# A change to a kernel

A Trainium2 kernel in raw Bass. Each change is traced through the code before it is run; then its result is given, and at the end why.

## The inputs

From the reference program:

~~~python
D_MODEL = 1024
BATCH = 1
SEQ = 256
DEPTH = 2
N_EVEN = (DEPTH + 1) // 2
N_ODD = DEPTH // 2
EPS = 1e-6
GM_GROUPS = 4
GM_CH = D_MODEL // 8
GM_WIDTH = GM_GROUPS * GM_CH
GM_CHUNK = 128
POOL_WINDOWS = (2, 4, 8, 16)
POOL_GROUPS = len(POOL_WINDOWS)
POOL_CH = D_MODEL // 8
POOL_WIDTH = POOL_GROUPS * POOL_CH
POOL_MAXW = max(POOL_WINDOWS)
EVEN_IN = 2 * GM_WIDTH + POOL_WIDTH
EVEN_MIX = GM_WIDTH + POOL_WIDTH
DA_HEADS = D_MODEL // 128
DA_QK_DIM = 64
DA_V_DIM = 2 * DA_QK_DIM
DA_Q_WIDTH = DA_HEADS * 2 * DA_QK_DIM
DA_V_WIDTH = DA_HEADS * DA_V_DIM
ODD_IN = 2 * DA_Q_WIDTH + DA_V_WIDTH
Q_BLOCK = 128
ROPE_THETA = 10000.0
PEER_HEADS = 8
PEER_NKEYS = 128
PEER_EXPERTS = PEER_NKEYS * PEER_NKEYS
PEER_QDIM = 256
PEER_HALF = PEER_QDIM // 2
PEER_TOPK = 16
PEER_TOKEN_BLOCK = 128
DEPTH_2 = 1
N_MEM = 256
D_MIX = D_MODEL
HEAD_DIM = 64
RET_WIDTH = D_MIX // 2
RWKV_WIDTH = D_MIX - RET_WIDTH
RET_HEADS = RET_WIDTH // HEAD_DIM
RWKV_HEADS = RWKV_WIDTH // HEAD_DIM
def setup_inputs(seed=0):
    out = dict(first_inputs(seed))
    for name, value in second_inputs(seed + 1).items():
        if name != "x":
            out[name + "_2"] = value
    return out
def setup_inputs(seed=0):
    import zlib
    import numpy as np
    out = dict(_drawn_inputs(seed))
    spreads = {}
    factors = {'norm_mix': 3.981,
     'norm_ffn': 3.41,
     'ev_g_v': 8.0,
     'ev_b_s': 7.454,
     'ev_pool_scale': 6.049,
     'od_lam_q1': 8.0,
     'od_g_sub': 7.06,
     'ret_gn_w_2': 2.876,
     'ret_gn_b_2': 7.042,
     'rwkv_w_up_2': 8.0,
     'rwkv_a0_2': 3.865,
     'rwkv_a_up_2': 3.745,
     'rwkv_k_k_2': 3.352,
     'rwkv_k_a_2': 2.755,
     'rwkv_gn_w_2': 3.26,
     'rwkv_gn_b_2': 7.379,
     'norm_xattn_2': 8.0,
     'norm_mem_2': 7.089,
     'norm_mlp_2': 5.928}
    for name, (base, spread) in spreads.items():
        noise = np.random.default_rng([zlib.crc32(name.encode()), seed]).standard_normal(out[name].shape)
        drawn = base * np.exp(spread * noise) if base else spread * noise
        out[name] = __import__('jax').numpy.asarray(drawn.astype(out[name].dtype))
    for name, factor in factors.items():
        out[name] = (out[name] * factor).astype(out[name].dtype)
    return out
~~~

## The kernel

This version passes the check below. Parts that the changes do not touch are left out, as marked.

~~~python
import math
import numpy as np
import concourse.bass as bass
from concourse import mybir
F32 = mybir.dt.float32
F32R = mybir.dt.float32r
I32 = mybir.dt.int32
U32 = mybir.dt.uint32
ALU = mybir.AluOpType
ACT = mybir.ActivationFunctionType
AX_X = mybir.AxisListType.X
P = 128
D = 1024
KB = D // P
T = 256
TT = T // P
BANK = 512
RING = 4
HEADS, TOPK, KEYS = 8, 16, 128
# ... lines 20 to 29 left out
def shape_constants():
# ... lines 31 to 61 left out
    attn_mask = np.concatenate([diag, np.zeros((P, P), np.float32), diag], axis=1)
# ... lines 63 to 75 left out
    before = (s < t) & chunk_same
# ... lines 77 to 87 left out
        self.sem = nc.alloc_semaphore(name)
# ... lines 89 to 93 left out
class Chain:
    def __init__(self, signal, engine):
        self.steps, self.engine, self.n = signal, engine, 0
    def __call__(self, instruction):
        self.n += 1
        instruction.then_inc(self.steps.sem, 1)
        self.engine.wait_ge(self.steps.sem, self.steps.at(self.n))
# ... lines 101 to 125 left out
class Core:
    def __init__(self, nc, dram):
# ... lines 128 to 151 left out
        self.work = sb("work", [P, 512])
        self.squares = sb("squares", [P, 2, T])
        self.kept = sb("kept", [P, 16 * T])
        self.kv = view(self.kept, 0, 16, T)
        self.later = view(self.kept, 0, 2, D)
        self.mem = view(self.kept, 0, KB, T)
        self.silu = self.kept[:, 2 * D:3 * D]
        self.gates = view(self.kept, 3 * D, RING, P)
        self.table = [nc.dram_tensor(f"gate_table{layer}", (P * P * P, 1), F32, kind="Internal").ap() for layer in range(2)]
        self.const = sb("const", [P, dram["resident"].shape[1]])
        self.cols = sb("cols", [P, dram["cols"].shape[1]])
        self.mod = sb("mod", [P, 2, 48])
        self.gain = sb("gain", [P, 4, KB])
        self.trig = sb("trig", [P, 4, T])
        self.pick = Picks(sb, self.kept[:, 3 * D + RING * P:4 * D].rearrange("p (t a b) -> p t a b", t=TT, a=TOPK))
# ... lines 167 to 171 left out
    def sig(self, name):
        if name not in self.flags:
            self.flags[name] = Signal(self.nc, name)
        return self.flags[name]
# ... lines 176 to 178 left out
    def col(self, name, n=None):
        a, b = COLS[name]
        return self.cols[:, a:b] if n is None else self.cols[:, a + n:a + n + 1]
    def keep_warm(self, count, bank=7):
        for _ in range(count):
            self.nc.tensor.matmul(self.bank[bank][:], self.c("zeros"), self.const[:, 0:BANK], start=True, stop=True)
# ... lines 185 to 252 left out
    def sum_squares(self, pe):
# ... lines 254 to 256 left out
        self.nc.tensor.matmul(sums, self.c("ones"), self.work[:, T:2 * T], start=True, stop=False)
# ... lines 258 to 261 left out
    def take_root(self, act, root):
        summed, logged = self.sig("square_sums"), self.sig("root_logged")
        act.wait_ge(summed.sem, summed.at(1))
        self.nc.scalar.activation(root, self.bank[4][:, 0:T], ACT.Ln, bias=self.c("eps"), scale=1.0 / D).then_inc(logged.sem, 1)
        act.wait_ge(logged.sem, logged.at(1))
        return self.nc.scalar.activation(root, root, ACT.Exp, scale=-0.5)
# ... lines 268 to 270 left out
    def square_apart(self, act, parts, src, n, ready=None):
        squared = self.sig("squared")
        if ready is not None:
# ... lines 274 to 304 left out
    def product(self, out, slot, rhs, k, start, stop):
        high, low = self.high[:, slot, k * P:(k + 1) * P], self.low[:, slot, k * P:(k + 1) * P]
        skip = not (start or stop)
        mm = None
# ... lines 309 to 315 stand in the diff
        multiplied, rounded, lowered = sig("norm_scaled"), sig("norm_rounded"), sig("norm_lowered")
        seg, k = self.take_segment()
        following = self.segments[k + 1] if (squares is not None or aside_act is not None) and k + 1 < len(self.segments) else None
        blocks = seg.count // groups
        per_turn = RING * groups
        scaled = view(self.arena, 0, KB, T)
        with nc.Block() as block:
            @block.sync
            def _(sp):
                for dst, name in loads:
                    sp.dma_start(dst, self.dram[name]).then_inc(loaded.sem, 16)
                self.stream(sp, seg, k)
                if loads:
                    sp.wait_ge(loaded.sem, loaded.at(16 * len(loads)))
            @block.tensor
            def _(pe):
                def begin(turn, b, g):
                    slot = (b * groups + g) % RING
                    if g == 0:
                        pe.wait_ge(free.sem, turn * RING + free.at(b + 1 - RING))
                    pe.wait_ge(sig(f"low{slot}_ready").sem,
                               turn * groups + ((b * groups + g) // RING + seg.first // RING + 1))
                    return slot
                def part(b, g, slot, c):
                    x = (rhs_high[:, g * KB + c, :], rhs_low[:, g * KB + c, :])
                    mm = self.product(self.bank[b][:, 0:T], slot, x, c, g + c == 0, g == groups - 1 and c == KB - 1)
                    if c == KB - 1:
                        mm.then_inc(used.sem, 1)
                def tiles(turn, only=range(RING)):
                    for b in only:
                        for g in range(groups):
# ... lines 347 to 349 left out
                if norm is None:
                    with pe.Fori(0, blocks // RING) as turn:
                        tiles(turn)
                else:
# ... lines 354 to 363 left out
                    if blocks > RING:
                        with pe.Fori(1, blocks // RING) as turn:
                            tiles(turn)
                if squares is not None:
                    self.sum_squares(pe)
                    self.keep_warm(ROOT_IDLE)
            def take_out(eng):
                def finish(i, t):
                    b = t // groups
                    eng.wait_ge(used.sem, i * per_turn + (seg.first + RING + t + 1))
                    take(i * RING + b, self.bank[b][:, 0:T]).then_inc(free.sem, 1)
# ... lines 375 to 380 left out
            written_out = norm is not None or squares is not None or aside is not None
            @block.scalar
            def _(act):
                finish, make = take_out(act) if engine == "scalar" else nothing, make_high(act)
                if not written_out:
                    self.paced(act, seg, per_turn, RING - 1, make, finish, groups, prepared=True)
                    return
                if squares is not None:
                    self.prepare_root()
                if norm is not None:
                    shift = norm[2]
                    for c in range(KB):
                        act.wait_ge(multiplied.sem, multiplied.at(c + 1))
# ... lines 394 to 399 stand in the diff
                    if done:
                        finish(n // per_turn, n % per_turn)
                    if squares is not None and done and last:
                        self.square(act, squares, n // groups, free if squares is self.x else None)
                    if n + RING - 1 < seg.count:
                        make(n // per_turn, n % per_turn + RING - 1)
                    elif following:
                        self.make_high(act, following, 0, n + RING - 1 - seg.count)
# ... lines 408 to 413 stand in the diff
            def _(dve):
                finish, make = take_out(dve) if engine == "vector" else nothing, make_low(dve)
                if not written_out:
                    self.paced(dve, seg, per_turn, RING - 1, make, finish, groups, prepared=True)
                    return
                if norm is not None:
                    src, gain, shift, by = norm
                    def low(c):
                        dve.wait_ge(rounded.sem, rounded.at(c + 1))
                        high = self.h_high[:, c, :].bitcast(F32)
                        if shift is None:
# ... lines 425 to 429 left out
                    for c in range(KB):
                        nc.vector.scalar_tensor_tensor(out=scaled[:, c, :], in0=src[:, c, :], scalar=gain[:, c:c + 1], in1=by,
# ... lines 432 to 435 left out
                steps = iter(()) if aside is None else aside(dve)
                for n in range(seg.count):
                    done = (n + 1) % groups == 0
                    if done:
                        if squares is not None and n // groups >= 2:
                            self.add_square(dve, n // groups - 1)
# ... lines 442 to 444 left out
                    elif following:
                        self.make_low(dve, following, 0, n + RING - 1 - seg.count)
                    for _ in range(per_tile):
                        next(steps, None)
                for _ in steps:
                    pass
        if squares is not None:
            self.close_root()
        if norm is not None:
            for s in (multiplied, rounded, lowered):
                s.close(KB)
        free.close(blocks)
        loaded.close(16 * len(loads))
    def copy_to(self, dst, func=ACT.Identity, offset=0):
        return lambda n, bank: self.nc.scalar.activation(dst[:, n + offset, :], bank, func)
    def add_to_x(self, gate=None):
        def fn(n, bank):
            x = self.x[:, n, :]
            if gate is None:
                return self.nc.vector.tensor_tensor(x, bank, x, ALU.add)
            return self.nc.vector.scalar_tensor_tensor(out=x, in0=bank, scalar=gate(n), in1=x, op0=ALU.mult, op1=ALU.add)
        return fn
# ... lines 467 to 470 left out
        eng.wait_ge(loaded.sem, loaded.at(16 * len(pairs)))
        return 16 * len(pairs)
# ... lines 473 to 479 stand in the diff
    if n < EARLY_MODS:
        n = (n - FIRST_MODS) % 16
        return core.arena[:, (16 + n) * D:(17 + n) * D]
    return core.later[:, n % 2, :]
def load_modulations(core, sp, q):
    first = FIRST_MODS + 4 * q
    buffer = core.arena[:, (16 + 4 * (q % 4)) * D:(20 + 4 * (q % 4)) * D].rearrange("p (n c) -> p n c", n=4)
    tiles = core.dram["ada_first"][first:first + 4].rearrange("n p c -> p n c")
    sp.dma_start(buffer, tiles).then_inc(core.sig(f"mod_chunk{q}_loaded").sem, 16)
def modulations(core, dve, blocks):
    nc, sig = core.nc, core.sig
    step, weighed = sig("mod_step"), sig("mod_weighed")
    link = Chain(step, dve)
    mod = core.mod[:].rearrange("p l n -> p (l n)")
    def biased(first, last):
        part = mod[:, first:last]
        link(nc.vector.tensor_tensor(part, part, core.col("ada_b")[:, first:last], ALU.add))
    def gain(layer, which, name):
        scale = core.mod[:, layer, (3 * which + 1) * KB:(3 * which + 2) * KB]
        link(nc.vector.scalar_tensor_tensor(out=core.gain[:, 2 * layer + which, :], in0=scale, scalar=1.0,
                                            in1=core.col(f"{name}{layer}"), op0=ALU.add, op1=ALU.mult))
    for n in blocks:
        if n < FIRST_MODS:
            dve.wait_ge(sig(f"mod{n}_loaded").sem, 16)
        elif n < EARLY_MODS:
            dve.wait_ge(sig(f"mod_chunk{(n - FIRST_MODS) // 4}_loaded").sem, 16)
        else:
            dve.wait_ge(sig(f"mod_slot{n % 2}_loaded").sem, 16 * ((n - EARLY_MODS) // 2 + 1))
        block = modulation_block(core, n)
        i = nc.vector.scalar_tensor_tensor(out=block, in0=block, scalar=1.0, in1=core.silu[:], op0=ALU.mult, op1=ALU.mult,
# ... lines 510 to 515 stand in the diff
            biased(0, 2 * KB)
            gain(0, 0, "norm_mix")
        elif n == 3 * KB - 1:
            biased(2 * KB, 3 * KB)
# ... lines 520 to 528 stand in the diff
def load_later_modulation(core, eng, n):
    if n >= 2 * MODS:
        return
    i = n - EARLY_MODS
    if i >= 2:
        eng.wait_ge(core.sig("mod_weighed").sem, i - 1)
    eng.dma_start(modulation_block(core, n), core.dram["ada_later"][i]).then_inc(core.sig(f"mod_slot{n % 2}_loaded").sem, 16)
CLEARINGS = 4
def clear_table(core, eng, layer):
    cleared, zeros = core.sig("table_cleared"), core.later[:, 0, :].unsqueeze(1).to_broadcast([P, P * P // D // CLEARINGS, D])
    table = core.table[layer].rearrange("(p c n w) o -> c p n (w o)", p=P, c=CLEARINGS, w=D)
    eng.wait_ge(core.sig("zeros_made").sem, layer + 1)
    for c in range(CLEARINGS):
        eng.dma_start(table[c], zeros).then_inc(cleared.sem, 16)
class MemoryProjection:
    def __init__(self, core):
        self.core = core
        self.seg, k = core.take_segment()
        self.following = core.segments[k + 1]
        self.used, self.kept = core.sig("tiles_used"), core.sig("memory_kept")
# ... lines 549 to 560 left out
    def lows(self, eng, *tiles):
        for n in tiles:
            self.low(eng, n)
            yield
    def bank(self, n):
        return self.core.bank[6 + n % 2][:, 0:T]
    def multiply(self, pe, *tiles):
        core = self.core
        for n in tiles:
            core.wait_turn(pe, self.seg, n // RING, n % RING)
            if n >= 2:
                pe.wait_ge(self.kept.sem, self.kept.at(n - 1))
# ... lines 573 to 575 left out
    def wait_kept(self, pe, n):
        pe.wait_ge(self.kept.sem, self.kept.at(n + 1))
    def keep(self, act, *tiles):
        core = self.core
        for n in tiles:
            act.wait_ge(self.used.sem, self.seg.first + RING + n + 1)
            core.nc.scalar.activation(core.kv[:, n, :], self.bank(n), ACT.Identity).then_inc(self.kept.sem, 1)
def setup(core):
    nc, sig = core.nc, core.sig
    row_loaded, cols_loaded, tables = sig("row_loaded"), sig("cols_loaded"), sig("tables_loaded")
    silu_kept = sig("silu_kept")
    with nc.Block() as block:
        @block.sync
        def _(sp):
            def load_first(n):
                sp.dma_start(modulation_block(core, n), core.dram["ada_first"][n]).then_inc(sig(f"mod{n}_loaded").sem, 16)
# ... lines 592 to 601 left out
        def _(act):
# ... lines 603 to 611 left out
            for k in range(KB):
                core.square_apart(act, view(core.scratch, 0, KB, T), core.x, k)
            core.take_root(act, core.work[:, 0:T])
            core.first_parts(act, "high")
        @block.gpsimd
        def _(pool):
            nc.gpsimd.memset(core.later[:, 0, :], 0.0).then_inc(sig("zeros_made").sem, 1)
        @block.tensor
        def _(pe):
            pe.wait_ge(tables.sem, 16)
            core.sum_parts(pe, view(core.scratch, 0, KB, T))
            core.keep_warm(12)
        @block.vector
        def _(dve):
# ... lines 626 to 629 left out
            for n, _ in enumerate(modulations(core, dve, range(0, FIRST_MODS))):
# ... lines 631 to 634 left out
def angle_parts(core):
    A = core.arena
    return (A[:, 8192:8192 + 2 * T].bitcast(I32), view(A, 8704, 2, T), A[:, 9216:9216 + T], view(A, 9472, 4, T))
def angles(core, dve, loads):
# ... lines 639 to 641 left out
    dve.wait_ge(loaded.sem, loaded.at(16 * loads))
    link(nc.vector.tensor_copy(pos_f, pos.rearrange("p (n t) -> p n t", n=2)))
    for which, freq in enumerate(("inv_freq_a", "inv_freq_b")):
        for quarter in range(2):
            out = angle[:, 2 * which + quarter, :]
            link(nc.vector.tensor_scalar(out, pos_f[:, which, :], core.c(freq), None, ALU.mult))
            yield
            link(nc.vector.tensor_scalar(turns, out, 1.0 / (2 * math.pi), 0.25 * quarter, ALU.mult, ALU.add))
            yield
            link(nc.vector.tensor_scalar(turns, turns, ROUND, None, ALU.add))
            yield
            link(nc.vector.tensor_scalar(turns, turns, ROUND, None, ALU.subtract))
            yield
# ... lines 655 to 657 left out
            for part in (high, mid, low):
                link(nc.vector.scalar_tensor_tensor(out=out, in0=turns, scalar=-part, in1=out,
                                                    op0=ALU.mult, op1=ALU.add))
                yield
            if quarter:
                link(nc.vector.tensor_scalar(out, out, math.pi / 2, None, ALU.add))
                yield
            link(nc.vector.tensor_scalar(out, out, 3.1415925, -3.1415925, ALU.min, ALU.max))
            yield
# ... lines 667 to 672 left out
def token_major(core, jobs, aside=None):
    nc, sig = core.nc, core.sig
    turned, kept = sig("turned"), sig("turned_kept")
    groups = []
    for src, dst in jobs:
        blocks = src.shape[1]
# ... lines 679 to 681 left out
    with nc.Block() as block:
        @block.tensor
        def _(pe):
            for n, (src, dst, t, b) in enumerate(groups):
                if n >= 4:
                    pe.wait_ge(kept.sem, kept.at(n - 3))
                transposes(core, pe, [src[:, b + i, t * P:(t + 1) * P] for i in range(4)], [core.bank[n % 4]], turned)
        @block.scalar
        def _(act):
            for n, (src, dst, t, b) in enumerate(groups):
                act.wait_ge(turned.sem, turned.at(n + 1))
                nc.scalar.activation(dst[:, t, b * P:(b + 4) * P], core.bank[n % 4][:], ACT.Identity).then_inc(kept.sem, 1)
# ... lines 694 to 700 left out
def even_mixer(core):
    nc, sig, A = core.nc, core.sig, core.arena
    proj = view(A, 2048, 12, T)
# ... lines 704 to 706 left out
    centred, squares, tokens = view(A, 5120, 4, T), view(A, 6144, 4, T), view(A, 7168, 2, 4 * P)
# ... lines 708 to 710 left out
    mask, cat = A[:, 13952:14080], view(A, 14336, 8, T)
# ... lines 712 to 716 left out
    root = core.work[:, 0:T]
    with nc.Block() as block:
# ... lines 719 to 737 left out
        def _(act):
# ... lines 739 to 742 left out
            nc.scalar.activation(root, var, ACT.Sqrt, bias=core.c("eps"), scale=1.0 / 512).then_inc(rooted.sem, 1)
# ... lines 744 to 773 left out
    token_major(core, [(centred, tokens)], aside=lambda dve: modulations(core, dve, range(30, 34)))
# ... lines 775 to 806 left out
    core.linear("vector", core.add_to_x(lambda n: core.mod[:, 0, n + 2 * KB:n + 2 * KB + 1]),
                aside=lambda dve: modulations(core, dve, range(34, 40)), squares=core.x, root=core.work[:, 0:T])
def mixer_norm(core, layer):
    return core.x, core.gain[:, 2 * layer, :], core.mod[:, layer, 0:KB], core.work[:, 0:T]
# ... lines 811 to 814 left out
def peer_queries(core, layer):
    nc, sig, A = core.nc, core.sig, core.arena
    queries, keys = view(A, 0, 16, T), view(A, 4096, 16, KEYS)
    loads = [(A[:, 4096:4096 + 16 * KEYS], f"peer_keys{layer}")]
    turning = layer == 0
    if turning:
        core.linear("scalar", core.copy_to(queries), loads=loads + [(angle_parts(core)[0], "positions")],
                    aside=lambda dve: angles(core, dve, len(loads) + 1), per_tile=3, norm=ffn_norm(core, layer))
    else:
        core.linear("scalar", core.copy_to(queries), loads=loads, norm=ffn_norm(core, layer))
    scored, kept = sig("keys_scored"), sig("key_scores_kept")
    with nc.Block() as block:
        @block.tensor
        def _(pe):
            for g in range(TT * 4):
                t, first = g // 4, (g % 4) * 4
                if g >= 4:
                    pe.wait_ge(kept.sem, kept.at(g - 3))
# ... lines 833 to 838 left out
        def _(act):
            for g in range(TT * 4):
                act.wait_ge(scored.sem, scored.at(g + 1))
                nc.scalar.activation(core.arena[:, SCORES_AT + g * BANK:SCORES_AT + (g + 1) * BANK], core.bank[g % 4][:], ACT.Identity) \
                    .then_inc(kept.sem, 1)
# ... lines 844 to 856 left out
def pick_experts(core, link, scores, t, h):
# ... lines 858 to 907 left out
    yield
    for s in range(2):
        i = nc.vector.tensor_tensor(b.sums[:, s], b.sums[:, s], b.at_f[:, t, s, :].unsqueeze(1).to_broadcast([P, 16, 16]), ALU.mult)
    link(i)
    yield
# ... lines 913 to 915 left out
    yield
    if t == 0:
        link(nc.vector.scalar_tensor_tensor(out=b.expert[:], in0=chosen[:, 0], scalar=float(P), in1=chosen[:, 1],
                                            op0=ALU.mult, op1=ALU.add))
        link(nc.vector.scalar_tensor_tensor(out=b.expert[:], in0=b.expert[:], scalar=float(P),
                                            in1=core.c("token").to_broadcast([P, TOPK]), op0=ALU.mult, op1=ALU.add))
        nc.vector.tensor_copy(b.spot[:, h], b.expert[:]).then_inc(core.sig("experts_picked").sem, 1)
    elif h == HEADS - 1:
        nc.vector.tensor_copy(b.firsts[:], b.chosen[:, 0, 1]).then_inc(core.sig("experts_picked").sem, 1)
    yield
# ... lines 926 to 935 left out
def load_gates(core, sp, layer, n):
    slot = n % RING
    if n >= RING:
        weighed = core.sig("acts_weighed")
        sp.wait_ge(weighed.sem, weighed.at(n - RING + 1))
# ... lines 941 to 947 left out
def peer_scores(core, layer):
    nc, sig = core.nc, core.sig
    used, free, step, picked = sig("tiles_used"), sig("bank_free"), sig("dve_step"), sig("experts_picked")
    exped, gated, turned, cleared = sig("gates_exped"), sig("gates_ready"), sig("turned"), sig("table_cleared")
# ... lines 952 to 956 left out
    gates = lambda n: b.expo[:, 0, n, :].unsqueeze(1) if n < HEADS else b.expo[:, 1]
    exp_at = {picked_at(h) + 2: h for h in range(HEADS)} | {PICKED_BY + 2: HEADS}
    gate_at = {picked_at(h) + 4: h for h in range(HEADS)} | {GATED_BY: HEADS}
    with nc.Block() as block:
        @block.sync
        def _(sp):
            if layer == 0:
                sp.wait_ge(cleared.sem, 16 * CLEARINGS)
                for n in range(EARLY_MODS, EARLY_MODS + 2):
                    load_later_modulation(core, sp, n)
            core.stream(sp, seg, k)
        @block.tensor
        def _(pe):
            with pe.Fori(0, P // RING) as turn:
# ... lines 971 to 981 left out
        def _(act):
            for n in range(P):
# ... lines 984 to 989 left out
                    core.make_high(act, following, 0, ahead - P)
                if ahead in exp_at:
# ... lines 992 to 999 stand in the diff
            scatter_gates(core, pool, layer, range(SCATTERED_EARLY))
        @block.vector
# ... lines 1002 to 1012 stand in the diff
                    total = b.total[:, 0:1] if h < HEADS else b.total[:, HEADS:2 * HEADS]
                    of = gates(h)
# ... lines 1015 to 1017 left out
                    nc.vector.tensor_tensor(of, of, total.unsqueeze(2).to_broadcast(list(of.shape)), ALU.mult) \
                        .then_inc(gated.sem, 1)
                while done < all_steps and done * PICKED_BY < n * all_steps:
                    next(picking)
# ... lines 1022 to 1034 left out
def peer_weigh(core, layer):
    nc, sig, b = core.nc, core.sig, core.pick
# ... lines 1037 to 1040 left out
    groups, ring, size = P // 4, 4, [P, 4, P]
    scattered, gated, cleared = sig("gates_scattered"), sig("gates_ready"), sig("table_cleared")
# ... lines 1043 to 1047 left out
    with nc.Block() as block:
# ... lines 1049 to 1057 left out
        def _(pe):
            def difference(g):
# ... lines 1060 to 1065 left out
                nc.tensor.matmul(out, b.firsts[:], eye[:, at:at + 4].unsqueeze(2).to_broadcast(size), start=True, stop=False)
                nc.tensor.matmul(out, eye, minus_iota.unsqueeze(1).to_broadcast(size), start=False, stop=True).then_inc(differ.sem, 1)
# ... lines 1068 to 1129 left out
def peer_output(core, layer):
    nc, sig = core.nc, core.sig
    used, summed, rounded, split = sig("tiles_used"), sig("experts_summed"), sig("act_rounded"), sig("act_split")
    early, late, turned = sig("early_tokens_kept"), sig("late_tokens_kept"), sig("turned")
    kept = sig("x_kept")
    seg, k = core.take_segment()
    following = core.segments[k + 1]
    beside = layer == 0
# ... lines 1138 to 1141 left out
    squares = view(core.arena, 4096, KB, T)
    weighed = sig("acts_weighed")
    mem_loaded, mem_squared, mem_added, mem_summed, mem_logged = (
        sig(n) for n in ("mem_loaded", "mem_squared", "mem_added", "mem_summed", "mem_logged"))
    mem_total = core.work[:, T:2 * T]
    with nc.Block() as block:
        @block.sync
        def _(sp):
            if not beside:
# ... lines 1151 to 1160 left out
        def _(pe):
# ... lines 1162 to 1179 left out
            if not beside:
# ... lines 1181 to 1194 left out
        def _(act):
            ahead = RING - 1
            for n in range(P):
                if n >= ahead:
                    act.wait_ge(used.sem, seg.first + RING + n - ahead + 1)
# ... lines 1200 to 1207 stand in the diff
                    if m >= 2:
                        act.wait_ge(mem_added.sem, max(1, m - 2))
                    nc.scalar.activation(core.squares[:, m % 2, :], core.mem[:, m, :], ACT.Square).then_inc(mem_squared.sem, 1)
            core.prepare_root()
            if not beside:
                act.wait_ge(mem_summed.sem, 1)
                nc.scalar.activation(mem_total, core.bank[0][:, 0:T], ACT.Ln, bias=core.c("eps"), scale=1.0 / D).then_inc(mem_logged.sem, 1)
# ... lines 1215 to 1221 left out
            for d in range(KB):
                core.square_apart(act, squares, core.x, d, kept)
            core.make_high(act, following, 0, 2)
# ... lines 1225 to 1231 stand in the diff
                slot = n % RING
                dve.wait_ge(rounded.sem, rounded.at(n + 1))
                nc.vector.tensor_tensor(core.act_low[:, slot, :], acts[:, n, :], core.act_high[:, slot, :].bitcast(F32),
# ... lines 1235 to 1237 left out
                if beside and n >= 9 and n % 4 == 1:
                    next(steps, None)
                if not beside and n >= 44 and n % 8 == 4 and 1 <= n // 8 - 5 < KB:
# ... lines 1241 to 1254 left out
            for d in range(KB):
                if d % 2 == 0:
                    dve.wait_ge(turned.sem, turned.at(d // 2 + 1))
                core.add_to_x(lambda n: core.mod[:, layer, 5 * KB + n:5 * KB + n + 1])(
                    d, core.bank[d // 2][:, (d % 2) * T:(d % 2 + 1) * T]).then_inc(kept.sem, 1)
# ... lines 1260 to 1265 left out
    kept.close(KB)
    core.close_parts_root()
    for s in (rounded, split, weighed):
# ... lines 1269 to 1276 left out
def rope(core, src, dst, pairs, cos, sin, clearing=False, memory=None):
    nc, sig = core.nc, core.sig
# ... lines 1279 to 1281 left out
    cosb, sinb = (a.unsqueeze(1).to_broadcast(two) for a in (cos, sin))
    side = core.scratch[:, 0:4 * BANK].rearrange("p (b n t) -> p b n t", b=4, n=2)
    with nc.Block() as block:
        @block.tensor
        def _(pe):
# ... lines 1287 to 1291 left out
            if memory is None:
# ... lines 1293 to 1295 left out
        if memory is not None:
# ... lines 1297 to 1304 left out
            @block.scalar
            def _(act):
                clear_table(core, act, 1)
        @block.gpsimd
        def _(pool):
            if clearing:
                nc.gpsimd.memset(core.later[:, 0, :], 0.0).then_inc(sig("zeros_made").sem, 1)
            for n in range(pairs):
                nc.gpsimd.tensor_tensor(dst[:, 2 * n:2 * n + 2, :], src[:, 2 * n:2 * n + 2, :], cosb, ALU.mult) \
                    .then_inc(straight.sem, 1)
        @block.vector
        def _(dve):
            link = Chain(step, dve)
# ... lines 1318 to 1329 left out
def block_rms(core, src, blocks, ones, count, eps, squares, root, centre=None, memory=None, tiles=(), highs=(), lows=()):
    nc, sig = core.nc, core.sig
    step, meaned, squared, summed, logged = (sig(n) for n in ("dve_step", "mean_ready", "squared", "square_sums", "logged"))
    flat = lambda a: a.rearrange("p n t -> p (n t)")
    banks = blocks // 2
    src_f, squares_f, root_f = flat(src), flat(squares), flat(root)
    with nc.Block() as block:
        @block.tensor
        def _(pe):
            if centre is not None:
# ... lines 1340 to 1346 left out
            if memory is None:
# ... lines 1348 to 1350 left out
        if memory is not None:
# ... lines 1352 to 1355 left out
        def _(act):
            core.prepare_root()
            if memory is not None:
# ... lines 1359 to 1365 left out
            if memory is not None:
                memory.keep(act, *tiles)
        @block.vector
        def _(dve):
            link = Chain(step, dve)
            for n in range(banks):
                part = slice(n * BANK, (n + 1) * BANK)
                if centre is not None:
# ... lines 1374 to 1381 left out
            if memory is not None:
                memory.low(dve, *lows)
    step.close(step.used)
    meaned.close(banks if centre is not None else 0)
    for s in (squared, summed, logged):
        s.close(banks)
def odd_mixer(core):
    nc, sig, A = core.nc, core.sig, core.arena
    proj, turned, tokens, o = view(A, 0, 24, T), view(A, 6144, 16, T), view(A, 10240, 2, 8 * P), view(A, 12288, 8, T)
    squares, root = view(A, 14336, 8, T), view(A, 16384, 8, T)
    mask = A[:, 18432:18432 + 384]
    probs = A[:, 18816:18816 + 2 * 768].rearrange("p (b m k) -> p b m k", b=2, m=2)
    combined, combined_T = view(A, 20352, 2, 384), view(A, 21120, 2, 384)
# ... lines 1395 to 1401 stand in the diff
    with nc.Block() as block:
        @block.tensor
        def _(pe):
            core.keep_warm(3)
        @block.vector
        def _(dve):
            link = Chain(step, dve)
            for i in range(2):
                link(nc.vector.tensor_tensor(product, lam[:, 2 * i], lam[:, 2 * i + 1], ALU.mult))
                link(nc.vector.tensor_reduce(minus_lam[:, i:i + 1], product, AX_X, ALU.add))
            nc.vector.tensor_scalar(gain, core.col("od_g_sub"), 1.0 - LAM_INIT, None, ALU.mult).then_inc(sig("lam_summed").sem, 1)
# ... lines 1413 to 1423 left out
    scored, peaked, exped, weighed, flipped, kept, mixed = (sig(x) for x in (
        "heads_scored", "heads_peaked", "heads_exped", "heads_weighed", "heads_flipped", "flips_kept", "heads_mixed"))
    scored_taken, mixed_taken = sig("scores_taken"), sig("mixed_taken")
    of = lambda a, h, m, i: a[:, 4 * (h % 2) + 2 * i + m:4 * (h % 2) + 2 * i + m + 1]
# ... lines 1428 to 1430 left out
    with nc.Block() as block:
        @block.tensor
        def _(pe):
# ... lines 1434 to 1444 left out
            for h in range(HEADS):
                if h + 2 < HEADS:
                    scores(h + 2)
                pe.wait_ge(weighed.sem, weighed.at(h + 1))
                if h >= 2:
                    pe.wait_ge(kept.sem, kept.at(h - 1))
# ... lines 1451 to 1455 left out
                pe.wait_ge(kept.sem, kept.at(h + 1))
# ... lines 1457 to 1464 left out
        def _(dve):
            link = Chain(step, dve)
            def peaks(h):
                dve.wait_ge(scored.sem, scored.at(h + 1))
                if h >= 2:
                    dve.wait_ge(weighed.sem, weighed.at(h - 1))
                s = probs[:, h % 2]
                for m in range(2):
                    i = nc.vector.scalar_tensor_tensor(out=s[:, m], in0=core.bank[2 * (h % 2) + m][:, 0:384], scalar=0.125,
                                                       in1=mask, op0=ALU.mult, op1=ALU.add)
# ... lines 1475 to 1481 left out
            for h in range(HEADS):
# ... lines 1483 to 1499 left out
                j.then_inc(weighed.sem, 1)
            step.used = link.n
        @block.scalar
        def _(act):
            for h in range(HEADS + 1):
# ... lines 1505 to 1515 left out
                if h < HEADS:
                    act.wait_ge(flipped.sem, flipped.at(h + 1))
                    src, dst = core.bank[4 + h % 2], combined_T[:, h % 2]
                    nc.scalar.activation(dst, src[:, 0:384], ACT.Identity).then_inc(kept.sem, 1)
    step.close(step.used)
    for s in (scored, peaked, exped, weighed, flipped, kept, mixed, scored_taken, mixed_taken):
        s.close(HEADS)
    block_rms(core, o, 8, "ones", P, core.c("eps"), squares, root)
    with nc.Block() as block:
        @block.vector
# ... lines 1526 to 1532 stand in the diff
    with nc.Block() as block:
        @block.vector
        def _(dve):
            for k in range(KB):
                nc.vector.scalar_tensor_tensor(out=core.x[:, k, :], in0=core.x[:, k, :], scalar=core.col(gain, k), in1=root,
                                               op0=ALU.mult, op1=ALU.mult).then_inc(kept.sem, 1)
        @block.scalar
        def _(act):
            core.prepare_root()
            for k in range(KB):
                core.square_apart(act, squares, core.x, k, kept)
            core.take_root(act, root)
# ... lines 1545 to 1549 left out
    kept.close(KB)
    core.close_parts_root()
def second_projection(core):
    nc, sig = core.nc, core.sig
    multiplied, rounded = sig("mem_scaled"), sig("mem_rounded")
    scaled, gain, root = view(core.arena, 14592, KB, T), core.col("norm_mem_2"), core.work[:, T:2 * T]
    def on_vector(dve):
        for c in range(KB):
            nc.vector.scalar_tensor_tensor(out=scaled[:, c, :], in0=core.mem[:, c, :], scalar=gain[:, c:c + 1], in1=root,
                                           op0=ALU.mult, op1=ALU.mult).then_inc(multiplied.sem, 1)
            yield
            yield
            dve.wait_ge(rounded.sem, rounded.at(c + 1))
            nc.vector.tensor_tensor(core.mem_low[:, c, :], scaled[:, c, :], core.mem_high[:, c, :].bitcast(F32), ALU.subtract)
            yield
    def on_scalar(act):
        for c in range(KB):
            yield
            act.wait_ge(multiplied.sem, multiplied.at(c + 1))
            nc.scalar.activation(core.mem_high[:, c, :], scaled[:, c, :], ACT.Identity).then_inc(rounded.sem, 1)
            yield
            yield
    core.linear("scalar", core.copy_to(view(core.arena, 0, 32, T)), norm=plain_norm(core, "norm_mix_2"), aside=on_vector,
                aside_act=on_scalar)
    multiplied.close(KB)
    rounded.close(KB)
def scaled_and_shifted(core, dst, src, gain, bias):
    for b in range(4):
        i = core.nc.vector.tensor_scalar(dst[:, b, :], src[:, b, :], core.col(gain, b), core.col(bias, b), ALU.mult, ALU.add)
    return i
def retention(core, memory):
    nc, sig, A = core.nc, core.sig, core.arena
    proj, turned, tokens = view(A, 0, 31, T), view(A, 10496, 8, T), view(A, 12544, 2, 4 * P)
    decay, scores = view(A, 13568, 8, 3 * P), view(A, 16640, 8, 3 * P)
    y, cat = view(A, 19712, 4, T), view(A, 20736, 8, T)
    rope(core, proj[:, 0:8], turned, 4, core.trig[:, 3, :], core.trig[:, 2, :], memory=memory)
# ... lines 1586 to 1592 left out
    later = [(A[:, 31744:31744 + 512], "rwkv_up"), (A[:, 32256:32768], "rwkv_g_up"), (core.scratch[0:32, 3584:4096], "rwkv_g_up_tail"),
             (core.scratch[:, 2048:2048 + 8 * P], "rwkv_masks")]
    n = [0]
    with nc.Block() as block:
# ... lines 1597 to 1631 left out
        def _(dve):
# ... lines 1633 to 1637 left out
            dve.wait_ge(loaded.sem, loaded.at(16 * (1 + len(later))))
# ... lines 1639 to 1658 left out
    centred, squares, root = view(A, 13568, 4, T), view(A, 14592, 4, T), view(A, 15616, 4, T)
# ... lines 1660 to 1662 left out
    with nc.Block() as block:
# ... lines 1664 to 1670 left out
        def _(act):
            nc.scalar.activation(squares, proj[:, 12:16], ACT.Silu).then_inc(gated.sem, 1)
# ... lines 1673 to 1684 left out
def rwkv(core, memory):
    nc, sig, A = core.nc, core.sig, core.arena
    proj, cat = view(A, 0, 31, T), view(A, 20736, 8, T)
# ... lines 1688 to 1694 left out
    sig_w, a, gate, kk, squares, norm = area(0), area(2), area(3), area(4), area(5), area(6)
    hidden, sums = sig("hidden_ready"), sig("low_rank_ready")
    with nc.Block() as block:
        @block.scalar
        def _(act):
            nc.scalar.activation(low[0:64], low[0:64], ACT.Tanh)
            nc.scalar.activation(proj[:, 29], proj[:, 29], ACT.Sigmoid)
            nc.scalar.activation(proj[0:32, 30], proj[0:32, 30], ACT.Sigmoid).then_inc(hidden.sem, 1)
# ... lines 1703 to 1739 left out
    with nc.Block() as block:
# ... lines 1741 to 1772 left out
        def _(act):
# ... lines 1774 to 1780 left out
            nc.scalar.activation(norm, norm, ACT.Exp, scale=-0.5).then_inc(rooted.sem, 1)
# ... lines 1782 to 1790 left out
    upto, before, inverse, rest = area(7), area(8), area(9), area(10)
# ... lines 1792 to 1835 left out
    token_major(core, [(a_in, a_tok), (b_end, b_tok), (k_end, k_tok), (v, v_tok)], aside=lambda dve: memory.lows(dve, 12, 13, 14))
# ... lines 1837 to 1847 left out
    def tile(t):
# ... lines 1849 to 1851 left out
        mask = lambda i: masks[:, i, :].unsqueeze(1).to_broadcast([P, 4, P])
# ... lines 1853 to 1875 left out
        with nc.Block() as block:
# ... lines 1877 to 1895 left out
            def _(dve):
                for level in range(6):
                    for g in range(2):
                        dve.wait_ge(full.sem, full.at(4 * level + g + 1))
                        nc.vector.tensor_tensor(M1[:, 4 * g:4 * g + 4, :], bank4(g), mask(level), ALU.mult).then_inc(out_ready.sem, 1)
# ... lines 1901 to 2004 left out
    centred, squares, root = area(0), area(1), area(2)
# ... lines 2006 to 2043 left out
def cross_attention(core):
    nc, sig, A = core.nc, core.sig, core.arena
# ... lines 2046 to 2052 left out
    scored, peaked, exped, weighed, flipped, kept, mixed, mixed_taken = (sig(x) for x in (
        "heads_scored", "heads_peaked", "heads_exped", "heads_weighed", "heads_flipped", "flips_kept", "heads_mixed", "mixed_taken"))
    scale = 1.0 / 16
    with nc.Block() as block:
        @block.tensor
        def _(pe):
# ... lines 2059 to 2067 left out
            for h in range(4):
                if h + 1 < 4:
                    scores(h + 1)
                pe.wait_ge(weighed.sem, weighed.at(h + 1))
                if h >= 2:
                    pe.wait_ge(kept.sem, kept.at(h - 1))
# ... lines 2074 to 2078 left out
                pe.wait_ge(kept.sem, kept.at(h + 1))
# ... lines 2080 to 2088 left out
        def _(dve):
            link = Chain(step, dve)
            for h in range(4):
# ... lines 2092 to 2099 left out
                j.then_inc(weighed.sem, 1)
            step.used = link.n
        @block.scalar
        def _(act):
            for h in range(5):
# ... lines 2105 to 2116 left out
                if h < 4:
                    act.wait_ge(flipped.sem, flipped.at(h + 1))
                    s = slice(2 * (h % 2), 2 * (h % 2) + 2)
                    nc.scalar.activation(probs_T[:, s, :], core.bank[2 + h % 2][:].rearrange("p (m t) -> p m t", m=2),
                                         ACT.Identity).then_inc(kept.sem, 1)
# ... lines 2122 to 2147 left out
def layouts(i):
# ... lines 2149 to 2158 left out
    for layer in range(2):
# ... lines 2160 to 2179 left out
    for layer in range(2):
# ... lines 2181 to 2191 left out
    out["od_lam"] = np.ascontiguousarray(np.tile(np.stack(
# ... lines 2193 to 2219 left out
def store(core, out):
    nc = core.nc
    stored, scaled = core.sig("stored"), core.sig("norm_scaled")
    gain, root = core.col("norm_final_2"), core.work[:, 0:T]
# ... lines 2224 to 2235 left out
def program(nc, dram, out, steps=STEPS, source=None):
    core = Core(nc, dram)
    for name in SEGMENTS:
        core.add_segment(name)
    for _, step in steps:
# ... lines 2241 to 2259 left out
~~~

## The check

Each version is built for the chip and then run in the instruction-level simulator with its race detector on. The run must end, and the outputs must be finite and agree with the reference within bounds. A version can fail by a data race, a semaphore race, a deadlock, NaN or inf, wrong values, a read of memory that it has not written, or a refusal by the build. The simulator fills memory that was never written with NaN and refuses most reads of bytes that still belong to an earlier tile.

## Change 1, to the kernel above

~~~diff
--- before.py
+++ after.py
@@ -309,7 +309,7 @@
         for i, (w, x) in enumerate(((high, rhs[0]), (high, rhs[1]), (low, rhs[0]))):
             mm = self.nc.tensor.matmul(out, w, x, start=(start and i == 0), stop=(stop and i == 2), skip_group_check=skip)
         return mm
-    def linear(self, engine, take, groups=1, rhs=None, loads=(), aside=None, per_tile=1, norm=None, squares=None, root=None, aside_act=None):
+    def linear(self, engine, take, groups=1, rhs=None, loads=(), aside=None, per_tile=1, norm=None, squares=None, root=None, aside_act=None, issue=None):
         nc, sig = self.nc, self.sig
         free, used, loaded = sig("bank_free"), sig("tiles_used"), sig("small_loaded")
         rhs_high, rhs_low = rhs or (self.h_high, self.h_low)
@@ -394,6 +394,7 @@
                         bias = 0.0 if shift is None else shift[:, c:c + 1]
                         nc.scalar.activation(self.h_high[:, c, :], scaled[:, c, :], ACT.Identity, bias=bias).then_inc(rounded.sem, 1)
                 steps = iter(()) if aside_act is None else aside_act(act)
+                issued = iter(()) if issue is None else issue(act)
                 for n in range(seg.count):
                     last = n + 1 == seg.count
                     done = (n + 1) % groups == 0
@@ -408,6 +409,7 @@
                     if squares is not None and done and not last:
                         self.square(act, squares, n // groups, free if squares is self.x else None)
                     next(steps, None)
+                    next(issued, None)
                 if squares is not None:
                     self.take_root(act, root)
             @block.vector
@@ -473,7 +475,10 @@
 MODS = 6 * KB
 FIRST_MODS = 2 * KB
 EARLY_MODS = 5 * KB
-LATER = 2 * MODS - EARLY_MODS
+IN_KEYS, IN_VALUES, IN_ODD = 12, 28, 12
+MIXED_BY = EARLY_MODS + IN_KEYS + IN_VALUES
+ODD_BY = MIXED_BY + IN_ODD
+KEYS_FROM = P - 2 * IN_KEYS
 def modulation_block(core, n):
     if n < FIRST_MODS:
         return core.arena[:, n * D:(n + 1) * D]
@@ -510,6 +515,9 @@
                                            accum_out=mod[:, n:n + 1])
         if n + 1 in (2 * KB, 3 * KB, 5 * KB, 2 * MODS):
             link(i)
+        elif n + 1 == MIXED_BY:
+            i.then_inc(weighed.sem, 1)
+            dve.wait_ge(weighed.sem, n + 1 - EARLY_MODS)
         elif n >= EARLY_MODS:
             i.then_inc(weighed.sem, 1)
         if n == 2 * KB - 1:
@@ -520,9 +528,11 @@
         elif n == 5 * KB - 1:
             biased(3 * KB, 5 * KB)
             gain(0, 1, "norm_ffn")
+        elif n == MIXED_BY - 1:
+            biased(EARLY_MODS, MIXED_BY)
+            gain(1, 0, "norm_mix")
         elif n == 2 * MODS - 1:
-            biased(EARLY_MODS, 2 * MODS)
-            gain(1, 0, "norm_mix")
+            biased(MIXED_BY, 2 * MODS)
             gain(1, 1, "norm_ffn")
         yield
     step.close(link.n)
@@ -992,8 +1002,8 @@
                     h = exp_at[ahead]
                     act.wait_ge(picked.sem, picked.at(h + 1))
                     nc.scalar.activation(gates(h), gates(h), ACT.Exp).then_inc(exped.sem, 1)
-                if layer == 0 and n % RING == RING - 1 and 3 <= n // RING < LATER // 2 + 3:
-                    load_later_modulation(core, act, EARLY_MODS + n // RING - 1)
+                if layer == 0 and n >= KEYS_FROM and n % 2 == 0:
+                    load_later_modulation(core, act, EARLY_MODS + 2 + (n - KEYS_FROM) // 2)
         @block.gpsimd
         def _(pool):
             pool.wait_ge(cleared.sem, 16 * CLEARINGS * (layer + 1))
@@ -1002,11 +1012,11 @@
         def _(dve):
             link = Chain(step, dve)
             picking = (i for t in range(TT) for h in range(HEADS) for i in pick_experts(core, link, scores, t, h))
-            steps = modulations(core, dve, range(EARLY_MODS, EARLY_MODS + LATER // 2))
+            steps = modulations(core, dve, range(EARLY_MODS, EARLY_MODS + IN_KEYS))
             done, all_steps = 0, TT * HEADS * PICK_STEPS
             for n in range(RING - 1, P):
                 core.make_low(dve, seg, n - n % RING, n % RING)
-                if layer == 0 and n >= 10 and n % RING == 2:
+                if layer == 0 and n >= KEYS_FROM and n % 2 == 0:
                     next(steps, None)
                 if n in gate_at:
                     h = gate_at[n]
@@ -1200,8 +1210,8 @@
                     core.make_high(act, seg, n - n % RING, n % RING)
                 act.wait_ge(weighed.sem, weighed.at(n + 1))
                 nc.scalar.activation(core.act_high[:, n % RING, :], acts[:, n, :], ACT.Identity).then_inc(rounded.sem, 1)
-                if beside and n >= 12 and n % 4 == 0:
-                    load_later_modulation(core, act, EARLY_MODS + LATER // 2 + n // 4 - 1)
+                if beside and n >= 12 and n % 4 == 0 and n // 4 - 1 < IN_VALUES + 2:
+                    load_later_modulation(core, act, EARLY_MODS + IN_KEYS + n // 4 - 1)
                 if not beside and n >= 40 and n % 8 == 0 and n // 8 - 5 < KB:
                     m = n // 8 - 5
                     act.wait_ge(mem_loaded.sem, 16)
@@ -1225,7 +1235,7 @@
             core.take_root(act, core.work[:, 0:T])
         @block.vector
         def _(dve):
-            steps = modulations(core, dve, range(EARLY_MODS + LATER // 2, 2 * MODS))
+            steps = modulations(core, dve, range(EARLY_MODS + IN_KEYS, MIXED_BY))
             for n in range(P):
                 if n + 1 < P and n + 1 >= WEIGHED_EARLY:
                     weigh(core, dve, acts, n + 1)
@@ -1395,7 +1405,18 @@
     lam = A[:, 21888:21888 + 256].rearrange("p (n d) -> p n d", n=4)
     peak, total, minus_lam = A[:, 22144:22152], A[:, 22152:22160], A[:, 22160:22164]
     product, gain = A[:, 22164:22164 + 64], A[:, 22228:22229]
-    core.linear("scalar", core.copy_to(proj), loads=[(mask, "attn_mask"), (lam, "od_lam")], norm=mixer_norm(core, 1))
+    def every_second(dve, blocks):
+        for _ in modulations(core, dve, blocks):
+            yield
+            yield
+    def loads(act, blocks):
+        for n in blocks:
+            yield
+            load_later_modulation(core, act, n)
+            yield
+    core.linear("scalar", core.copy_to(proj), loads=[(mask, "attn_mask"), (lam, "od_lam")], norm=mixer_norm(core, 1),
+                aside=lambda dve: every_second(dve, range(MIXED_BY, ODD_BY)),
+                issue=lambda act: loads(act, range(MIXED_BY + 2, ODD_BY + 2)))
     rope(core, proj[:, 0:16], turned, 8, core.trig[:, 1, :], core.trig[:, 0, :], clearing=True)
     token_major(core, [(proj[:, 16:24], tokens)])
     step, act_step = sig("dve_step"), sig("lam_exped")
@@ -1526,7 +1547,9 @@
         def _(dve):
             nc.vector.scalar_tensor_tensor(out=o, in0=o, scalar=gain, in1=root, op0=ALU.mult, op1=ALU.mult)
     core.split(o, core.h_high, core.h_low)
-    core.linear("vector", core.add_to_x(lambda n: core.mod[:, 1, n + 2 * KB:n + 2 * KB + 1]), squares=core.x, root=core.work[:, 0:T])
+    core.linear("vector", core.add_to_x(lambda n: core.mod[:, 1, n + 2 * KB:n + 2 * KB + 1]), squares=core.x, root=core.work[:, 0:T],
+                aside=lambda dve: every_second(dve, range(ODD_BY, 2 * MODS)),
+                issue=lambda act: loads(act, range(ODD_BY + 2, 2 * MODS)))
 def norm_in_place(core, gain):
     nc, kept = core.nc, core.sig("x_kept")
     root, squares = core.work[:, 0:T], view(core.arena, 4096, KB, T)
~~~

### Trace

1. Hunks in order.
 - `linear` gains `issue`, a generator advanced once per tile on ScalarE after `next(steps, None)`.
 - Constants: MODS 48, EARLY_MODS 40, IN_KEYS 12, IN_VALUES 28, IN_ODD 12. These give MIXED_BY 80, ODD_BY 92 and KEYS_FROM 104.
 - `modulations`: block 79 increments `mod_weighed` and waits on it. After it come `biased(40, 80)` and `gain(1, 0)`; after block 95 come `biased(80, 96)` and `gain(1, 1)`.
 - `peer_scores`: loads and weighings move to even n from 104.
 - `peer_output`: loads end at `n // 4 - 1 < 30`, and weighings cover 52..79.
 - `odd_mixer`, first `linear`: weighs 80..91 and loads 82..93 into `core.later`.
 - `odd_mixer`, last `linear`: weighs 92..95 and loads 94, 95.

2. `peer_scores` counts. Sync loads 40 and 41. ScalarE at n = 104, 106, ..., 126 loads `40 + 2 + (n - 104) // 2`, which is 42..53. VectorE at the same n weighs 40..51. Load 42 has i = 2 and waits `mod_weighed >= 1`, given by block 40 at VectorE's n = 104. Could this lock? VectorE at 104 needs tile parts that ScalarE makes ahead of its own n, and its gate work needs exps issued at smaller ScalarE n. At n = 116 load 48 waits for 7, which is block 46 at VectorE's n = 116. At n = 126 load 53 waits for 12, which is block 51 at VectorE's n = 126. No cycle shows in the printed lines.

3. The generator now gets 12 `next` calls for 12 blocks, so it rests at the last `yield` and `step.close(link.n)` may not run. None of blocks 40..51 calls `link`, so the count to close is zero and nothing is lost.

4. `peer_output` counts. VectorE at n = 9, 13, ..., 117 weighs 52..79, and the next call at 121 runs the close. ScalarE at n = 12 loads 40 + 12 + 2 = 54; at n = 64 it loads 67; at n = 120 it loads 81. Load 81 has i = 41 and waits for 40, which block 79 supplies at VectorE's n = 117. The counts fit, with 80 and 81 left loaded ahead.

5. Block 79: `i.then_inc(weighed.sem, 1)`, then a wait for `n + 1 - EARLY_MODS` = 40. Blocks 40..79 give exactly 40, so the wait is reachable and covers the accumulator columns that `biased(40, 80)` reads. The VectorE page of the Trainium skill warns that same-engine order does not make a read after write safe, and this wait answers that warning. `gain(1, 0)` reads layer 1 scale columns 56..63, below 80. The mixer shift is 48..55 and the mixer gate is 64..71, all biased by then.

6. The tail: `gain(1, 1)` reads scale columns 80..87, biased after block 95, whose `link(i)` waits for it. Columns 72..79 hold the ffn shift, biased once in the first range. Columns 80..95 are biased once in the second. No column is biased twice or skipped.

7. First odd `linear`, 24 tiles. `every_second` weighs at tile 0, 2, ..., 22: blocks 80..91. `loads` yields first, so block 82 is loaded at tile 1, 83 at tile 3, 92 at tile 21 and 93 at tile 23. Load 82 has i = 42 and waits for 41, given by block 80. Load 92 has i = 52 and waits for 51, given by block 90, the previous holder of slot 0. Reuse of a slot inside this `linear` is ordered. The keyword `loads=` takes a list and does not collide with the local function.

8. Who else uses the slots while 92 and 93 are in flight or waiting? `modulation_block(92)` is `core.later[:, 92 % 2, :]`, slot 0; 93 is slot 1. The sole consumer wait for 92 is in `modulations`: `mod_slot0_loaded >= 16 * (52 // 2 + 1)` = 432. Block 90's wait is for 416 and does not cover load 92. Block 92 is weighed in the last `linear`.

9. Between the two stands `rope(core, proj[:, 0:16], turned, 8, ..., clearing=True)`. Its GpSimd block begins:
 `if clearing: nc.gpsimd.memset(core.later[:, 0, :], 0.0).then_inc(sig("zeros_made").sem, 1)`.
 That writes the same 1024 columns of slot 0. Is it ordered after the DMA? No wait precedes it in the printed block. An engine joining at the end of a `Block` would order instructions, but the DMA page of the Trainium skill says data has landed only at the completion semaphore's full count. ScalarE issued load 92 and nobody waits for 432 before the memset. DMA write and GpSimd write are unordered.

10. Could a late wait inside the first `linear` close this? Its sync wait is on `small_loaded`; the aside generator ends at block 91. Neither is `mod_slot0_loaded` at 432. In the former schedule block 95 was weighed in `peer_output`, so slot 0 had been drained before the memset. The new split removes that.

11. Consequences of the same overlap. `clear_table(core, act, 1)` waits `zeros_made >= 2` and sends slot 0 to the gate table; this read is also unordered with load 92. If the load lands first, the memset wipes it, and block 92 later multiplies zeros by `core.silu`, giving mod column 92 only its bias. That column is an ffn gate of layer 1, so values would be wrong too.

12. Last `linear`, 8 tiles: load 94 at tile 1 waits for 53, block 92 at tile 0; load 95 at tile 3 waits for 54, block 93 at tile 2. Counts fit. Load 94 also rewrites slot 0, and its printed `mod_weighed` wait does not itself cover the table clearing's reads, whose printed waiter is the `table_cleared` wait in `peer_scores`. A wait in left-out lines cannot be excluded.

13. Weighing: semaphore counts and loops balance, so a hang is unlikely. The earliest fault is load 92 into `core.later[:, 0, :]` against the `rope` memset of the same bytes, with no wait between them on any schedule. Wrong values would follow behind it. The forecast is a data race.

Verdict before the run: it fails with a data race (chance of passing: 3 in 100).

### Result

The version failed with a data race.

~~~text
RaceCondition: Single-core race (core 0)
WRITE(kept) without proper synchronization with prior op WRITE(kept) that updates mod_slot0_loaded to 432, but this WRITE only waited on mod_slot0_loaded >= 416. The prior op is SDMA packets on HWDGE queue of Activation (qActDynamicHW) engines 0,1,2,3,4,5,6,7,8,9,10,11,12,13,14,15 (#58 on engine 0).
Prior Instruction I-7408 : ACT DMACopy wait:S[mod_weighed]>=51 out=[dt.float32@kept_set:[[4096, 128], [1, 1024]]] in=[dt.float32@ada_later_dram_set+6815744:[[1024, 128], [1, 1024]]] queue=qActDynamicHW mode=Copy oob_is_err=True cce_op=AluOpType.bypass single_packet=False ant_dge_precooked=True  update:S[mod_slot0_loaded]+=16
Current Instruction I-7548 :  PL Memset out=[dt.float32@kept_set:[[4096, 128], [1, 1024]]] mode=Const constant=0  update:S[zeros_made]++1
~~~

## Trying a fix

Step 9 found this. Prior write I-7408 is load 92, which raises `mod_slot0_loaded` to 432; current write I-7548 is `rope`'s memset, ordered only to 416. Load 92 must follow `clear_table`'s reads (step 11) and precede the last `linear`, whose first tile weighs it.

~~~diff
--- before.py
+++ after.py
@@ -1417,5 +1417,5 @@
     core.linear("scalar", core.copy_to(proj), loads=[(mask, "attn_mask"), (lam, "od_lam")], norm=mixer_norm(core, 1),
                 aside=lambda dve: every_second(dve, range(MIXED_BY, ODD_BY)),
-                issue=lambda act: loads(act, range(MIXED_BY + 2, ODD_BY + 2)))
+                issue=lambda act: loads(act, range(MIXED_BY + 2, ODD_BY)))
     rope(core, proj[:, 0:16], turned, 8, core.trig[:, 1, :], core.trig[:, 0, :], clearing=True)
     token_major(core, [(proj[:, 16:24], tokens)])
@@ -1547,4 +1547,9 @@
         def _(dve):
             nc.vector.scalar_tensor_tensor(out=o, in0=o, scalar=gain, in1=root, op0=ALU.mult, op1=ALU.mult)
+        @block.scalar
+        def _(act):
+            act.wait_ge(sig("table_cleared").sem, 2 * 16 * CLEARINGS)
+            for n in range(ODD_BY, ODD_BY + 2):
+                load_later_modulation(core, act, n)
     core.split(o, core.h_high, core.h_low)
     core.linear("vector", core.add_to_x(lambda n: core.mod[:, 1, n + 2 * KB:n + 2 * KB + 1]), squares=core.x, root=core.work[:, 0:T],
~~~

The `table_cleared >= 128` wait puts loads 92 and 93, and later 94, behind the memset and all clearing reads. Load 92 still raises slot 0 to 432, and its wait for 51 is met before `rope`. Both loads are issued before the last `linear`, so its first weighing cannot block against ScalarE's squares. The remaining risks are left-out lines that overwrite `core.silu` or the slots during the odd mixer, and a second fault that the race hid. Chance of passing: 84 in 100.

The patched version passed the check.

The pass confirms that loads 92 and 93, held for `table_cleared` at 128, end the race, and that the new block does not hang; the patched version was not run on a chip. It cures the fault and gives up the overlap of both loads with the first odd `linear`. Load 93 is held longer than needed: its slot 1 is never zeroed. "Must follow ... and precede the last `linear`" is too strong: load 92 has to come before its wait, so another queue inside that `linear` could issue it. No other printed place needs mending.

## Why change 1 failed

The deciding rule is on the Trainium skill's DMA page: data has landed only at the completion semaphore's full count. A wait for an earlier load of the same slot does not stand in for it.

The passing kernel weighed the last blocks, 68 to 95, in `peer_output`, before this memset, so slot 0 was drained and dead when `rope` zeroed it.

A chip would be harmed (not run): if the load lands after the memset, modulation weights may be copied into the gate table in place of zeros.

The trace in hindsight. The trace's forecast was right, and for the real cause. Steps 8 and 9 decided it, and both hold.

The first run settles step 9's question whether anything orders the memset behind load 92. Step 11's erased block and step 12's overwriting of the clearing's source by load 94 were not run. In the patched version ScalarE waits for the clearing before it issues 92, 93 and 94, so neither can occur.

Step 2's no-cycle finding covered printed lines only. The patched version keeps that load schedule in `peer_scores` and ran to its end.

To carry over. When a prefetch is stretched over later phases, list every other writer and reader of its ring slots in those phases, memsets and clearing sources included. For each, check for a wait on the last load's full completion count, since waits for earlier loads do not cover it, and that the loaded block has been used by then; or issue the load only after a wait for those uses.
